# A change to a kernel

A Trainium2 kernel in raw Bass. Each change is traced through the code before it is run; then its result is given, and at the end why.

## The inputs

From the reference program:

~~~python
D_MODEL = 1024
BATCH = 1
SEQ = 512
DEPTH = 2
CHUNK = 64
EPS = 1e-6
PLE_DIM = 256
D_FF = 2816
FFN_RES = 0.5
N_EVEN = (DEPTH + 1) // 2
N_ODD = DEPTH // 2
GLA_HEADS = 4
GLA_V = D_MODEL // 2
GLA_DV = GLA_V // GLA_HEADS
GLA_QK = GLA_V // 2
GLA_DK = GLA_QK // GLA_HEADS
GLA_RANK = 16
GLA_GATE_TEMP = 16.0
LRU_WIDTH = D_MODEL // 2
LRU_BLOCKS = 8
LRU_BW = LRU_WIDTH // LRU_BLOCKS
CONV_W = 4
LRU_C = 8.0
MIX0_SPLITS = [int(c) for c in np.cumsum([GLA_QK, GLA_QK, GLA_V, GLA_V, GLA_RANK, LRU_WIDTH])]
MIX0_COLS = 2 * GLA_QK + 2 * GLA_V + GLA_RANK + 2 * LRU_WIDTH
MIX0_OUT = GLA_V + LRU_WIDTH
HG_DK = 128
HG_HEADS = D_MODEL // HG_DK
HG_DV = 128
HG_K = HG_HEADS * HG_DK
HG_V = HG_HEADS * HG_DV
MIX1_SPLITS = [HG_K, 2 * HG_K, 2 * HG_K + HG_V]
MIX1_COLS = 2 * HG_K + 2 * HG_V
MLA_HEADS = 8
QK_NOPE_DIM = 64
QK_ROPE_DIM = 32
V_HEAD_DIM = 64
Q_LORA_RANK = 256
KV_LORA_RANK = 128
QK_HEAD_DIM = QK_NOPE_DIM + QK_ROPE_DIM
D_ATTN = MLA_HEADS * V_HEAD_DIM
def setup_inputs(seed=0):
    out = dict(first_inputs(seed))
    for name, value in second_inputs(seed + 1).items():
        if name != "x":
            out[name + "_2"] = value
    return out
def setup_inputs(seed=0):
    import zlib
    import numpy as np
    out = dict(_drawn_inputs(seed))
    spreads = {}
    factors = {'ple_norm': 4.833,
     'gla_gate_bias': 3.187,
     'gla_head_norm': 2.734,
     'lru_conv_b': 2.976,
     'lru_ba': 8.0,
     'lru_bx': 8.0,
     'hgrn_lb_logits': 8.0,
     'hgrn_head_norm': 2.746,
     'norm2_w_2': 2.731,
     'b_ada_2': 3.376,
     'q_a_norm_w_2': 8.0,
     'kv_a_norm_w_2': 8.0,
     'q_nope_norm_w_2': 8.0,
     'q_pe_norm_w_2': 8.0,
     'k_nope_norm_w_2': 8.0,
     'k_pe_norm_w_2': 8.0,
     'conv_b_2': 8.0,
     'd_skip_2': 3.068,
     'ssd_norm_w_2': 4.032}
    for name, (base, spread) in spreads.items():
        noise = np.random.default_rng([zlib.crc32(name.encode()), seed]).standard_normal(out[name].shape)
        drawn = base * np.exp(spread * noise) if base else spread * noise
        out[name] = __import__('jax').numpy.asarray(drawn.astype(out[name].dtype))
    for name, factor in factors.items():
        out[name] = (out[name] * factor).astype(out[name].dtype)
    return out
~~~

## The kernel

This version passes the check below. Parts that the changes do not touch are left out, as marked.

~~~python
import numpy as np
from contextlib import ExitStack
import concourse.bass as bass
from concourse import mybir
F32 = mybir.dt.float32
F32R = mybir.dt.float32r
I32 = mybir.dt.int32
ALU = mybir.AluOpType
ACT = mybir.ActivationFunctionType
AX = mybir.AxisListType
MUL, ADD, SUB, MAX, MIN = ALU.mult, ALU.add, ALU.subtract, ALU.max, ALU.min
D, S, NF, FT, EPS = 1024, 512, 2816, 22, 1e-6
# ... lines 13 to 34 left out
class Engine:
    def __init__(self, e):
        self.e, self.seen, self.prev, self.side = e, {}, None, []
    def wait_ge(self, sig, key):
        if self.e is None:
            return
        v = sig.value[key]
        if self.seen.get(sig.sem.name, 0) < v:
            self.seen[sig.sem.name] = v
            self.e.wait_ge(sig.sem, v)
# ... lines 45 to 49 left out
    def dma(self, dst, src):
        return self.issue(lambda e: e.dma_start(dst, src))
    def beside(self, chain):
        self.side.append(chain)
        return chain
    def advance(self):
        for c in list(self.side):
            if next(c, 0) == 0 and c in self.side:
                self.side.remove(c)
    def finish(self, chain):
        while chain in self.side:
            self.advance()
class Scalar(Engine):
    def f(self, out, in_, func, **kw):
        return self.issue(lambda e: e.activation(out, in_, func, **kw))
class Vector(Engine):
    def tt(self, out, a, b, op):
        return self.issue(lambda e: e.tensor_tensor(out, a, b, op))
    def ts(self, out, a, s1, op0, s2=None, op1=None):
        if op1 is None:
            return self.issue(lambda e: e.tensor_scalar(out, a, s1, None, op0))
        return self.issue(lambda e: e.tensor_scalar(out, a, s1, s2, op0, op1))
    def stt(self, out, a, s, b, op0, op1):
        return self.issue(lambda e: e.scalar_tensor_tensor(out=out, in0=a, scalar=s, in1=b, op0=op0, op1=op1))
    def copy(self, out, a):
        return self.issue(lambda e: e.tensor_copy(out, a))
    def recip(self, out, a):
        return self.issue(lambda e: e.reciprocal(out, a))
    def scan(self, out, m, a):
        return self.issue(lambda e: e.tensor_tensor_scan(out, m, a, 0.0, MUL, ADD))
    def rmin(self, out, a):
        return self.issue(lambda e: e.tensor_reduce(out, a, AX.X, MIN))
    def rsum(self, out, a):
        return self.issue(lambda e: e.tensor_reduce(out, a, AX.X, ADD))
    def turn_squares(self, out, a):
        return self.issue(lambda e: e.transpose(out, a))
    def set(self, out, v):
        return self.issue(lambda e: e.memset(out, v))
    def select(self, out, pattern, base, mult, op, fill):
        return self.issue(lambda e: e.affine_select(out=out, in_=out, compare_op=op, fill=fill, base=base,
                                                    pattern=pattern, channel_multiplier=mult))
class Tensor(Engine):
    def mm(self, out, l, r, start=True, stop=True):
        return self.issue(lambda e: e.matmul(out, l, r, start=start, stop=stop, skip_group_check=True))
    def tr(self, out, in_, ident):
        return self.issue(lambda e: e.transpose(out, in_, ident))
    def three(self, out, hi, lo, a_h, a_l, start, stop):
        self.mm(out, lo, a_h, start, False)
        self.mm(out, hi, a_l, False, False)
        return self.mm(out, hi, a_h, False, stop)
INS = ['x', 'p', 'ffn_norm', 'ffn_w1', 'ffn_w3', 'ffn_w2', 'mix_norm', 'ple_norm', 'ple_proj', 'ple_gate',
       'final_norm', 'm0_w_in', 'gla_gate_up', 'gla_gate_bias', 'gla_head_norm', 'lru_conv_w', 'lru_conv_b',
       'lru_wa', 'lru_ba', 'lru_wx', 'lru_bx', 'lru_lambda', 'm0_w_out', 'm1_w_in', 'hgrn_lb_logits',
       'hgrn_head_norm', 'm1_w_out', 'c_2', 'positions_2', 'norm1_w_2', 'norm2_w_2', 'w_ada_2', 'b_ada_2',
       'w_in_2', 'q_a_norm_w_2', 'w_q_up_2', 'kv_a_norm_w_2', 'w_kv_up_2', 'q_nope_norm_w_2',
       'q_pe_norm_w_2', 'k_nope_norm_w_2', 'k_pe_norm_w_2', 'conv_w_2', 'conv_b_2', 'dt_bias_2', 'a_log_2',
       'd_skip_2', 'ssd_norm_w_2', 'w_out_2', 'w_gate_up_2', 'w_down_2', 'inv_freq']
STAGES = [("ffn", 0, 0), ("mix0",), ("ffn", 0, 1), ("ple", 0), ("ffn", 1, 0), ("mix1",), ("ffn", 1, 1),
          ("ple", 1), ("final",), ("mix2", 0), ("ffn2", 0), ("mix2", 1), ("ffn2", 1)]
NEXT = dict(zip(STAGES, [*STAGES[1:], None]))
BEFORE = dict(zip(STAGES[1:], STAGES))
SHIFTED = {3: (0, 1, 2), 4: (3, 4, 5), 5: (6, 7)}
ADDED = {2: (0,), 3: (1, 2), 4: (3,), 5: (4, 5), 6: (6,)}
ADDED_LATE = {2: (0,), 3: (1, 2), 4: (3,), 5: (4,), 6: (5,)}
DEFERRED = ("ffn", "mix0", "mix1", "ple")
FIRST = {"ffn": [("w1", 0), ("w1", 1), ("w3", 0)], "ffn2": [("w1", 0), ("w1", 1)], "mix0": [("lr", 0), ("k", 0), ("k", 1)],
# ... lines 116 to 125 stand in the diff
BETWEEN = [("xb", 4), ("xb", 5), ("xb", 6), ("xb", 7), ("z", 2), ("z", 3)]
TURNED = [(0,), (1,), (2,), (3,), (4, 5), (6, 7), (), ()]
def parts_of(s):
    if WOVEN[s]:
        return (range(0, 7), ((0, 8), (8, 6))), (range(7, 11), ((14, 8),))
    return (range(0, 11), ((0, 8), (8, 8), (16, 6))),
def rounds(s):
    left = None
    def rest():
        yield "part", *left, 3
        yield "part", *left, 2
        yield "joined", *left, 0
    for js, ks in parts_of(s):
        for j in js:
            for w in ("w1", "w3"):
                if (w, j) in WOVEN[s]:
                    for p in PARTS:
                        yield "part", w, j, p
                    if left:
                        yield from rest()
                    yield "part", w, j, 7
                    yield "joined", w, j, 1
                    left = w, j
                    continue
                yield "run", w, 2 * j, 0
                if left:
                    yield from rest()
                    left = None
                    yield "run", w, 2 * j + 1, 0
                    yield "post", w, 2 * j, 0
                else:
                    yield "post", w, 2 * j, 0
                    yield "run", w, 2 * j + 1, 0
                yield "post", w, 2 * j + 1, 0
        for m in range(4):
            for k in ks:
                for a in range(2):
                    yield "out", k, 2 * m + a, (k == ks[0]) + 2 * (k == ks[-1]) + 4 * (ks[-1][0] + ks[-1][1] == FT)
                    if left:
                        yield from rest()
                        left = None
def build(nc, I, out):
    with ExitStack() as ctx:
        off = [nc.sbuf_base + (-nc.sbuf_base) % 64]
        def place(name, shape, dt, o):
            return nc.alloc_sbuf_tensor_at(name, shape, dt, offset=o)
        def sb(name, shape, dt=F32, alias=None):
            n = 4 * int(np.prod(shape[1:]))
            o = off[0] if alias is None else alias
            if alias is None:
                off[0] += n + (-n) % 32
            return place(name, shape, dt, o), o
        x, _ = sb("x", [128, 8, S])
        hh, o_h = sb("hh", [128, 8, S], F32R)
        hl, o_l = sb("hl", [128, 8, S], F32R)
        sp, _ = sb("sp", [128, 16, S], F32, o_h)
        ar, o_a = sb("ar", [128, 2 * FT, S])
        uh, _ = sb("uh", [128, FT, S], F32R, o_a)
        ul, _ = sb("ul", [128, FT, S], F32R, o_a + FT * S * 4)
        ch, _ = sb("ch", [128, 8, S], F32R, o_a)
        cl, _ = sb("cl", [128, 8, S], F32R, o_a + 8 * S * 4)
        raw = [sb(f"raw{i}", [128, 2048])[0] for i in range(RAW)]
        wh = [sb(f"wh{i}", [128, 1024], F32R)[0] for i in range(SUBS)]
        wl = [sb(f"wl{i}", [128, 1024], F32R)[0] for i in range(SUBS)]
        VT, _ = sb("VT", [128, 3 * 128])
        identr, _ = sb("ident", [128, 128], F32R)
        ident = identr[:, :].bitcast(F32)
        ones, _ = sb("ones", [128, 128])
        quarter, _ = sb("quarter", [128, 128])
        above, _ = sb("above", [128, 128], F32R)
        turns, _ = sb("turns", [128, 2, 4, 16])
        rowv, _ = sb("rowv", [128, 144])
        R, _ = sb("R", [128, S])
        sq = [sb(f"sq{i}", [128, S])[0] for i in range(2)]
        acc, _ = sb("acc", [128, S])
# ... lines 201 to 203 left out
        adab, _ = sb("ada", [128, 512])
        adaq, _ = sb("adaq", [128, 64])
        mod, _ = sb("mod", [128, 96])
        G, _ = sb("G", [128, 8])
        small, _ = sb("small", [128, 160])
# ... lines 209 to 240 left out
        hi_part, squared, curved = signal("hi_part"), signal("squared"), signal("curved")
# ... lines 242 to 245 left out
        def chunk(key, names, kt, width, pieces, parts):
            n = len(chunks)
            chunks.append((kt, width, pieces))
            for i, (nm, pt) in enumerate(zip(names, parts)):
                c, w, t0, tn = pt if len(pt) == 4 else (*pt, 0, kt)
                G_of[(key, *nm)] = n_mm[0]
                order.append(("mm", n_mm[0], n, c, w, t0, tn))
# ... lines 253 to 265 left out
        def plan_ada(n):
            for _ in range(n):
# ... lines 268 to 270 left out
                chunks.append((8, 256, [(0, I['w_ada_2'][l][:, c * 256:c * 256 + 256])]))
                order.append(("ada", i, n))
                tail[n] = (ada_summed, i)
                ada_at.append(n_mm[0])
                if i % 8 == 7:
                    ada_due[max(n_mm[0] + 1, 5)] = i
        def plan_ffn(key, w1, w3, w2):
            at = {}
            for what, w, i, p in rounds(key):
                j = i if what in ("part", "joined") else i // 2
                if what in ("part", "run", "out"):
                    if (w, j) not in at:
                        at[w, j] = len(chunks)
                        kt, move = 8, (w1 if w == "w1" else w3)[:, 256 * j:256 * j + 256] if what != "out" else None
                        if what == "out":
                            kt, move = w[1], w2[128 * w[0]:128 * (w[0] + w[1]), 256 * j:256 * j + 256]
                        chunks.append((kt, 256, [(0, move)]))
                    n = at[w, j]
                    tail[n] = (lo_split, n_mm[0])
                    if what == "part":
                        G_of[(key, w, j, "part", p)] = n_mm[0]
                        part_of[n_mm[0]] = key, w, j, p
                        order.append(("mm", n_mm[0], n, p, 0, 0, 0))
                    else:
                        G_of[(key, "w2", w[0], i) if what == "out" else (key, w, i)] = n_mm[0]
                        order.append(("mm", n_mm[0], n, 128 * (i % 2), 128, 0, chunks[n][0]))
                    n_mm[0] += 1
                plan_ada(ADA_AFTER[key].get((what, w, i), 0))
        for st in STAGES:
            if st[0] == "ffn":
# ... lines 301 to 335 left out
            elif st[0] == "ffn2":
# ... lines 337 to 341 left out
        def raw_view(n):
            kt, width, _ = chunks[n]
            return raw[n % RAW][:, 0:kt * width].rearrange("p (t n) -> p t n", t=kt)
        room, before, halves, filled = {}, {}, [0], {}
# ... lines 346 to 357 left out
        for g, (s, w, j, p) in part_of.items():
# ... lines 359 to 362 left out
        for o in order:
            if o[0] == "ada":
                lo_order.append((max(due[last], 2), last, 1, o))
            else:
                last = o[1]
                lo_order.append((due[last], last, 0, o))
        for g, (s, w, j, p) in part_of.items():
            at_part = {c: due[G_of[(s, w, j, "part", c)]] for c in (1, 3, 4, 5)}
            if p == 1:
                lo_order.append((due[g], g, 1, ("mix", 7, part_of[g], shape[g][0])))
            elif p == 4:
                lo_order.append((due[g] + 1, -3, 0, ("mix", 6, part_of[g], shape[g][0])))
                lo_order.append((due[g] + 1, -1, 0, ("mix", 5, part_of[g], shape[g][0])))
            elif p == 3:
                late = at_part[3] - 2 <= at_part[5]
                lo_order.append((max(at_part[3] - 2, at_part[5]), g if late else -2, 1, ("mix", 3, part_of[g], shape[g][0])))
# ... lines 379 to 396 left out
        woven_at = {}
        for st in STAGES:
            for i, (w, j) in enumerate(sorted(WOVEN.get(st, ()), key=lambda c: (c[1], c[0]))):
                woven_at[st, w, j] = i
        def first_of(s):
            return min(g for k, g in G_of.items() if k[0] == s)
        def h_end(s):
            names = {"ffn": ("w3", 21), "ffn2": ("w3", 21), "mix0": ("xg", 3), "mix1": ("g", 7), "ple": ("gate", 7), "mix2": ("z", 3)}
# ... lines 405 to 410 left out
        for l in range(2):
            shift_of[G_of[(("ffn2", l), "w1", 0)]] = (("ffn2", l), 0)
            for q in range(4):
                shift_of[G_of[(("mix2", l), "T", q)]] = (("mix2", l), 4 * (q // 2))
        def end_of(s):
            return max(g for k, g in G_of.items() if k[0] == s)
        vec_at, vec_moves, vec_rows = {}, [], [0, 128, 256]
        def vec(name, tile, src=None, n=None, pieces=None):
# ... lines 419 to 421 left out
            for dst, s in pieces or [((0, n, 0, 128), src)]:
                vec_moves.append((tile, V[p + dst[0]:p + dst[1], tile, dst[2]:dst[3]], s))
# ... lines 424 to 459 left out
        def u_high(s, t):
            return uh[:, t - 14 if WOVEN[s] and t > 13 else t, :]
        def u_low(s, t):
            return ul[:, t if not WOVEN[s] or t > 13 else low_slot[t], :]
# ... lines 464 to 477 left out
        def apart():
            for _ in range(4):
                yield 1
        bank_of = {}
        class Banks:
            def __init__(self, pe):
                self.pe, self.turn, self.held, self.kept = pe, 0, set(), {}
            def take(self, key, hold=False, freed=None):
                while self.turn % 8 in self.held:
# ... lines 487 to 504 left out
        def left_of(key):
            return (left(key), key)
        def pe_program(e):
# ... lines 508 to 516 left out
            def weights(g, k=4):
# ... lines 518 to 520 left out
                hi, lo, _ = split_views(g)
# ... lines 522 to 525 left out
            def freed(s, name):
                if name[0] == "out":
                    return (x_new, (s, name[1]))
                if s[0] in ("ffn", "ffn2") and name[0] == "w3":
                    return (worked, (s, "gv", name[1]))
            def begin(s, names, ah, al, key, ks=range(8)):
                for _ in slices_of(s, names, ah, al, key, ks):
                    pass
            def slices_of(s, names, ah, al, key, ks):
                bs = []
                for k in ks:
                    a_h, a_l = tile(ah, k), tile(al, k)
                    for i, n in enumerate(names):
                        g = G_of[(s, *n)]
                        if i == len(bs):
                            step(g)
                            begun.add(g)
                            bs.append(banks.take((s, *n), True, freed(s, n)))
# ... lines 544 to 647 left out
            def opened(s, names):
                gs = [G_of[(s, *n)] for n in names]
                bs = []
                for g, n in zip(gs, names):
                    step(g)
                    begun.add(g)
                    bs.append(banks.take((s, *n), True, freed(s, n)))
# ... lines 655 to 673 left out
            def enter(s):
# ... lines 675 to 677 left out
                if s[0] in DEFERRED:
# ... lines 679 to 687 left out
                    if s == STAGES[0]:
# ... lines 689 to 691 left out
                        product(s, ("w3", 1), hh, hl, (s, "h"), True)
                        begun.add(G_of[(s, "w3", 1)])
# ... lines 694 to 710 left out
            def output():
                for t in range(8):
                    while t not in shown:
# ... lines 714 to 723 left out
            def woven_part(s, w, j, p):
# ... lines 725 to 728 left out
                elif p == 4:
                    banks.take((s, "Y", w, j), True)
                b = ps((s, "X" if p in (1, 6, 7) else "Y", w, j))
# ... lines 732 to 753 left out
                elif p == 2:
                    banks.drop((s, "Y", w, j))
            def out_run(s, nxt, k0, kt, t, p):
# ... lines 757 to 771 left out
                if p & 6 == 6 and nxt is None:
                    shown.append(t)
            def emptied_by(s, p, t):
                return (worked, (s, "turned", p & 4, t)) if s[0] == "ffn" else (x_new, (s, t)) if p & 4 else (worked, (s, "first", t))
            def ffn(s, nxt):
                chain = None
                for what, w, i, p in rounds(s):
                    if what == "run":
                        product(s, (w, i), hh, hl, (s, "h"))
                    elif what == "part":
                        woven_part(s, w, i, p)
                    elif what == "out":
# ... lines 784 to 831 left out
            def mix0(s, nxt):
# ... lines 833 to 841 left out
                def decay():
# ... lines 843 to 847 left out
                    for _ in range(6):
# ... lines 849 to 932 left out
            def mix1(s, nxt):
# ... lines 934 to 936 left out
                def decay(g):
                    for _ in range(11):
                        yield 1
                dec = []
                for t in range(8):
                    product(s, ("z", t), hh, hl, h)
                    if t % 4 == 3:
                        dec.append(pe.beside(decay(t // 4)))
# ... lines 945 to 1018 left out
            def mix2(s, nxt):
# ... lines 1020 to 1278 left out
                for _ in slices:
                    pass
                out_product(s, nxt, False, mixed_h, mixed_l)
            def constants():
# ... lines 1283 to 1288 left out
                for _ in range(6):
# ... lines 1290 to 1301 left out
            for _ in range(4):
# ... lines 1303 to 1314 left out
            for _ in range(14):
# ... lines 1316 to 1319 left out
            for i, s in enumerate(STAGES):
                if i == 1:
                    pe.finish(con)
                {"ffn": ffn, "ffn2": ffn, "mix0": mix0, "mix1": mix1, "mix2": mix2, "ple": ple, "final": final}[s[0]](s, NEXT[s])
        def act_program(e):
# ... lines 1325 to 1327 left out
            def step(g):
                while at[0] < len(hi_order) and due[hi_order[at[0]]] <= g:
                    i = hi_order[at[0]]
                    at[0] += 1
                    hi, _, src = split_views(i)
# ... lines 1333 to 1365 left out
            def norm_tile(s, t):
                name, i = {"ffn": lambda: ("ffn_norm", 16 * s[1] + 8 * s[2]), "mix0": lambda: ("mix_norm", 0),
# ... lines 1368 to 1395 left out
            def modulated(s, sh, t):
# ... lines 1397 to 1402 left out
                else:
                    act.wait_ge(*((formed, (s, "h0", t)) if t < 7 else (used, G_of[(s, "w1", 1)])))
# ... lines 1405 to 1413 left out
            def enter(s):
# ... lines 1415 to 1417 left out
                if s[0] in DEFERRED:
                    begin(s, names[:2])
                    if s == STAGES[0]:
                        step(1)
                        next(con)
                        product(s, "w3", 1)
                        begun.add(G_of[(s, "w3", 1)])
# ... lines 1425 to 1432 left out
                        for c in range(2):
                            act.wait_ge(formed, (s, "pt", c))
                            act.f(ch[:, c, :], ps((s, "pt", c))[:, :], ACT.Copy).then_inc(hi_part, (s, "p", c))
                    product(s, *names[2])
                    begun.add(G_of[(s, *names[2])])
                    act.wait_ge(formed, ("al", s))
                    act.f(R[:, :], ps(("al", s))[:, :], ACT.Copy).then_inc(left(("al", s)), ("al", s))
                    return
                if s[0] == "mix2":
                    entered(s)
                    return
                begin(s, names)
                for t in range(8):
                    if t == 5:
                        step(G_of[(s, "w1", 1)])
                    modulated(s, 3, t)
                act.f(R[:, :], ps(("al", s))[:, :], ACT.Copy).then_inc(left(("al", s)), ("al", s))
            def output():
                bufs = [T1[0], T1[1], T3[0], T3[1], sq[0], sq[1], acc, R]
                for t in range(8):
                    while t not in shown:
                        yield 1
                    if t < 6:
                        yield 1
                    if t == 7:
                        act.wait_ge(formed, ("res", "half"))
                        key = ("res", "half")
                        act.f(bufs[t][:, 0:256], ps(key)[:, 0:256], ACT.Copy).then_inc(left(key), key)
                    elif t % 2 or t == 6:
                        act.wait_ge(formed, ("res", t))
                        act.f(bufs[t][:, :], ps(("res", t))[:, :], ACT.Copy).then_inc(left(("res", t)), ("res", t))
            shown = []
            def gated(s, w, t):
                a = t % 2
                if w == "w3":
                    act.wait_ge(worked, (s, "gv", t))
                    act.f(u_high(s, t), T3[a][:, :], ACT.Copy).then_inc(hi_part, (s, "u", t))
                elif (w, t // 2) in WOVEN[s]:
                    if s[0] == "ffn":
                        act.wait_ge(worked, (s, "gate", t))
                    else:
                        act.wait_ge(*((worked, (s, "odd", w, t // 2)) if a else left_of((s, "Y", w, t // 2))))
                    act.f(T1[a][:, :], T1[a][:, :], ACT.Silu).then_inc(curved, (s, "g", t))
                elif s[0] == "ffn":
                    act.wait_ge(*left_of((s, "w1", t)))
                    act.f(T1[a][:, :], T1[a][:, :], ACT.Silu).then_inc(curved, (s, "g", t))
                elif t < 2:
                    act.wait_ge(*left_of((s, "w1", t)))
                    act.wait_ge(*left_of((s, "c")))
                    act.f(T1[a][:, :], T1[a][:, :], ACT.Silu, bias=t8[4][:, a:a + 1]).then_inc(curved, (s, "g", t))
                else:
                    act.wait_ge(used, G_of[(s, "w1", t)])
                    act.wait_ge(worked, (s, "gv", t - 2))
                    act.f(T1[a][:, :], ps((s, "w1", t))[:, :], ACT.Silu).then_inc(left((s, "w1", t)), (s, "w1", t))
            def differences(s):
                for _ in range(1 if s[0] == "ffn" else 4):
                    yield 1
                for some in ((0, 2), (1, 3)):
                    for c in some:
                        act.wait_ge(worked, (s, "diff", c))
                        act.f(diff_h[:, c, :, :], diff[:, c, :, :], ACT.Copy).then_inc(hi_part, (s, "diff", c))
                    yield 1
            def woven_part(s, w, j, p):
                g = G_of[(s, w, j, "part", p)]
                step(g)
                act.advance()
# ... lines 1499 to 1504 stand in the diff
                    act.wait_ge(used, g)
                    act.f(pq[:, 256:S], b[:, 0:256], ACT.Copy).then_inc(curved, (s, "p16", w, j))
                elif p == 7:
                    act.wait_ge(used, g)
                    act.f(acc[:, 0:256], b[:, 0:256], ACT.Copy).then_inc(left((s, "X", w, j)), (s, "X", w, j))
            def ffn(s, nxt):
                if WOVEN[s]:
                    act.beside(differences(s))
                chain, later = None, []
                for what, w, i, p in rounds(s):
                    if what == "run":
                        product(s, w, i)
# ... lines 1517 to 1535 stand in the diff
                                shown.append(i)
                enter(nxt)
                if nxt is None:
                    act.finish(chain)
            def out_product(s, nxt, rest=False):
                if not rest:
                    begin(s, [("out", 0), ("out", 1)])
                for t in range(8):
                    product(s, "out", t)
                    if t == 0:
                        step(G_of[(s, "out", 1)])
                    after(nxt, t)
                enter(nxt)
            def ple(s, nxt):
                added = ADDED_LATE if nxt[0] == "final" else ADDED
                normed = norm_tile if nxt[0] in DEFERRED else gained
                for k in range(8):
                    product(s, "gate", k)
                    if k == 7:
                        for t in range(2):
                            normed(nxt, t)
                    act.wait_ge(*left_of((s, "gate", k)))
                    act.f(A(16 + k), T3[k % 2][:, :], ACT.Sigmoid).then_inc(curved, (s, "g", k))
                    for t in added.get(k, ()):
                        squares(nxt, t)
                normed(nxt, 2)
                if nxt[0] == "final":
                    squares(nxt, 6)
                    normed(nxt, 3)
                    squares(nxt, 7)
                else:
                    squares(nxt, 7)
                    normed(nxt, 3)
                if nxt[0] == "final":
                    step(G_of[(normed_by(nxt), "T", 0)])
                for t in range(4, 8):
                    normed(nxt, t)
                enter(nxt)
            def final(s, nxt):
                entered(nxt)
                act.wait_ge(formed, ("al", s))
                act.f(R[:, :], ps(("al", s))[:, :], ACT.Copy).then_inc(left(("al", s)), ("al", s))
            def part(key, src, dst):
                act.f(dst, src, ACT.Copy).then_inc(hi_part, key)
            def mix0(s, nxt):
                Gc = sm[:, 0:16].rearrange("p (j c) -> p j c", j=2)
                kdt = A(8, 2).rearrange("p a n -> p (a n)").rearrange("p (b n) -> p b n", b=4)
                bufs = [T1[0], T1[1], T3[0], T3[1]]
                for n in (("lr", 0), ("k", 0), ("k", 1)):
                    product(s, *n)
                def decay():
                    w2 = A(0, 2)
                    for j in range(2):
                        act.wait_ge(formed, (s, "gate", j))
                        act.f(A(j), ps((s, "gate", j))[:, :], ACT.Abs, bias=col("gla_gate_bias", j)).then_inc(curved, (s, "abs", j))
                    yield 1
                    act.own()
                    act.f(w2, w2, ACT.Exp, scale=-1.0).then_inc(curved, (s, "exp"))
                    act.own()
                    act.f(w2, w2, ACT.Ln, bias=1.0).then_inc(curved, (s, "ln"))
                    yield 1
                    yield 1
                    for j in range(2):
                        act.wait_ge(worked, (s, "scan", 1))
                        act.f(Gc[:, j, :], A(16 + j).rearrange("p (c n) -> p c n", n=64)[:, :, 63], ACT.Exp,
                              scale=1 / 16).then_inc(curved, (s, "gc", j))
# ... lines 1602 to 1700 left out
            def mix1(s, nxt):
# ... lines 1702 to 1739 left out
                for t in range(8):
                    product(s, "z", t)
                    if t % 4 == 3:
                        dec.append(act.beside(decay(t // 4)))
# ... lines 1744 to 2047 left out
            def split(g, half):
                hi, _, src, key = slices(g, half)
# ... lines 2050 to 2073 left out
            for i, s in enumerate(STAGES):
                if i == 1:
                    act.finish(con)
                {"ffn": ffn, "ffn2": ffn, "mix0": mix0, "mix1": mix1, "mix2": mix2, "ple": ple, "final": final}[s[0]](s, NEXT[s])
        def dve_program(e):
# ... lines 2079 to 2082 left out
            def shifted(g, some=None):
                s, first = shift_of[g]
                n, _, _, t0, tn = shape[g]
                w, rows, o = (256, some, 24) if s[0] == "ffn2" else (424, range(t0, t0 + tn), 0)
                src = raw_view(n)
                dve.wait_ge(raw_in[n % RAW], n)
                for t in rows:
                    k = first + t
                    shift = mod[:, 48 * s[1] + o + k:48 * s[1] + o + k + 1]
                    if k == 0:
                        dve.wait_ge(*left_of(("ada", 47 if s[1] else 23)))
                        if s[0] == "ffn2":
                            dve.wait_ge(formed, (("mix2", s[1]), "row"))
                        elif s[1]:
                            dve.wait_ge(formed, (("ffn2", 0), "c"))
# ... lines 2098 to 2102 left out
            def chunk_turned():
                i = unturned.pop()
# ... lines 2105 to 2110 left out
            def step(g):
                waiting = list(unturned)
# ... lines 2113 to 2115 left out
            def mixed_weights(dst, chunk, n):
                s, w, j, _ = chunk
# ... lines 2118 to 2128 left out
            def split_ahead(g):
# ... lines 2130 to 2138 left out
                while at[0] < len(lo_order) and lo_order[at[0]][0] <= g:
# ... lines 2140 to 2147 left out
                    else:
                        _, i, n = o
# ... lines 2150 to 2165 left out
                        unturned.append(i)
# ... lines 2167 to 2196 left out
            def norm_tile(s, t):
                name, i = {"ffn": lambda: ("ffn_norm", 16 * s[1] + 8 * s[2]), "mix0": lambda: ("mix_norm", 0),
# ... lines 2199 to 2263 left out
            def enter(s):
# ... lines 2265 to 2267 left out
                if s[0] in DEFERRED:
# ... lines 2269 to 2286 left out
                    if s == STAGES[0]:
                        product(s, "w3", 1)
                        begun.add(G_of[(s, "w3", 1)])
# ... lines 2290 to 2298 left out
                step(G_of[(s, "w1", 1)])
                dve.wait_ge(formed, (s, "c"))
                dve.rsum(t8[4][:, 0:2], ps((s, "c"))[:, 0:256].rearrange("p (a n) -> p a n", a=2)).then_inc(left((s, "c")), (s, "c"))
            def output():
                bufs = [T1[0], T1[1], T3[0], T3[1], sq[0], sq[1], acc, R]
                for t in range(8):
                    while t not in shown:
# ... lines 2306 to 2316 left out
            def silu_done(s, t):
                plain = s[0] == "ffn2" and t > 1 and ("w1", t // 2) not in WOVEN[s]
                dve.wait_ge(*(left_of((s, "w1", t)) if plain else (curved, (s, "g", t))))
# ... lines 2320 to 2322 left out
            def run_done(s, w, t):
                a = t % 2
                if w == "w1":
                    if s[0] == "ffn" or t < 2:
                        dve.wait_ge(used, G_of[(s, "w1", t)])
                        dve.wait_ge(*left_of(("al", s)))
                        dve.tt(T1[a][:, :], ps((s, "w1", t))[:, :], R[:, :], MUL).then_inc(left((s, "w1", t)), (s, "w1", t))
                    return
                dve.wait_ge(used, G_of[(s, "w3", t)])
# ... lines 2332 to 2334 left out
                dve.tt(T3[a][:, :], ps((s, "w3", t))[:, :], T1[a][:, :], MUL).then_inc(worked, (s, "gv", t))
                low_gated(s, t)
            def joined(s, w, j, a):
                t = 2 * j + a
                to = (T1 if w == "w1" else T3)[a][:, :]
                y = ps((s, "Y", w, j))
                dve.wait_ge(*((worked, (s, "gv", t - 2)) if w == "w1" else (lo_part, (s, "u", t - 2))))
# ... lines 2342 to 2345 left out
                else:
                    dve.wait_ge(used, G_of[(s, w, j, "part", 2)])
                    dve.wait_ge(curved, (s, "p16", w, j))
                    dve.tt(to, y[:, :], sq[woven_at[s, w, j] % 2][:, :], ADD).then_inc(left((s, "Y", w, j)), (s, "Y", w, j))
            def gated(s, w, t):
                to = (T1 if w == "w1" else T3)[t % 2][:, :]
                done = (worked, (s, "odd", w, t // 2)) if t % 2 else left_of((s, "Y", w, t // 2))
                dve.wait_ge(*done)
                if w == "w1":
                    dve.tt(to, to, R[:, :], MUL).then_inc(worked, (s, "gate", t))
                else:
                    silu_done(s, t)
                    dve.tt(to, to, T1[t % 2][:, :], MUL).then_inc(worked, (s, "gv", t))
            def differences(s):
                if s[0] == "ffn2":
# ... lines 2361 to 2378 left out
                yield 1
                for some in ((0, 2), (1, 3)):
                    for c in some:
                        dve.wait_ge(worked, (s, "diff", 3))
                        dve.wait_ge(hi_part, (s, "diff", c))
                        dve.tt(diff_l[:, c, :, :], diff[:, c, :, :], diff_h[:, c, :, :].bitcast(F32), SUB).then_inc(lo_part, (s, "diff", c))
                    yield 1
            def added(s, nxt, t, p):
                dve.wait_ge(used, end_run(s, t, p))
                b = ps((s, "o", p & 4, t))
                key = (x_new, (s, t)) if p & 4 else (worked, (s, "first", t))
                if s[0] == "ffn":
                    dve.tt(T1[t % 2][:, :], b[:, :], R[:, :], MUL).then_inc(worked, (s, "turned", p & 4, t))
                    x_free(s, t)
                    dve.own()
                    dve.stt(x[:, t, :], T1[t % 2][:, :], 0.5, x[:, t, :], MUL, ADD).then_inc(*key)
                    return
                x_free(s, t)
                f = mod[:, 48 * s[1] + 40 + t:48 * s[1] + 41 + t]
                if not p & 4 or nxt or t < 7:
                    dve.stt(x[:, t, :], b[:, :], f, x[:, t, :], MUL, ADD).then_inc(*key)
                    return
                dve.stt(x[:, t, 0:256], b[:, 0:256], f, x[:, t, 0:256], MUL, ADD).then_inc(x_new, (s, "half"))
                dve.stt(x[:, t, 256:S], b[:, 256:S], f, x[:, t, 256:S], MUL, ADD).then_inc(*key)
            def end_run(s, t, p):
                return G_of[(s, "w2", parts_of(s)[-1 if p & 4 else 0][1][-1][0], t)]
            def out_run(s, nxt, k0, kt, t, p):
                step(G_of[(s, "w2", k0, t)])
                dve.advance()
                if p & 4 and nxt and nxt[0] == "mix2":
                    for q in {(2, 0, 1): (0,), (3, 0, 0): (1, 2), (3, 0, 1): (3,)}.get((t // 2, 0 if k0 in (14, 16) else k0, t % 2), ()):
                        shifted(G_of[(nxt, "T", q)])
            def ffn(s, nxt):
                if WOVEN[s]:
                    token = dve.beside(differences(s))
                    if s[0] == "ffn":
                        next(token)
                        next(token)
                chain, later = None, []
                def settle():
                    for c in list(later):
                        c[0] -= 1
                        if c[0] == 0:
                            later.remove(c)
                            if c[1] == "low":
                                low_gated(s, c[2])
                            else:
                                gated(s, *c[1:])
                                if c[1] == "w3":
                                    later.append([2, "low", c[2]])
                for what, w, i, p in rounds(s):
                    if what == "run":
                        product(s, w, i)
                    elif what == "part":
                        step(G_of[(s, w, i, "part", p)])
                        dve.advance()
                    if what in ("part", "post"):
                        settle()
                    if what == "post":
                        run_done(s, w, i)
                    elif what == "joined":
                        joined(s, w, i, p)
                        if w == "w3" or s[0] == "ffn":
                            later.append([1, w, 2 * i + p])
                    elif what == "out":
                        if p & 5 == 5 and i == 0:
                            if nxt is None:
# ... lines 2446 to 2455 stand in the diff
                            after(nxt, i)
                            if nxt is None:
                                shown.append(i)
                enter(nxt)
                if nxt is None:
                    dve.finish(chain)
            def out_product(s, nxt, gate=None, rest=False):
                if nxt[0] == "ffn2":
                    gains(nxt, "norm2", 4).then_inc(worked, (nxt, "G"))
                if not rest:
                    begin(s, [("out", 0), ("out", 1)])
                for t in range(8):
                    product(s, "out", t)
                    dve.wait_ge(used, G_of[(s, "out", t)])
                    x_free(s, t)
                    b = ps((s, "out", t))
                    if gate:
                        dve.stt(x[:, t, :], b[:, :], gate(t), x[:, t, :], MUL, ADD).then_inc(x_new, (s, t))
                    else:
                        dve.tt(x[:, t, :], b[:, :], x[:, t, :], ADD).then_inc(x_new, (s, t))
                    if t == 0:
                        step(G_of[(s, "out", 1)])
                    after(nxt, t)
                    if nxt[0] == "ffn2" and t in SHIFTED:
                        shifted(G_of[(nxt, "w1", 0)], SHIFTED[t])
                enter(nxt)
            def ple(s, nxt):
                added = ADDED_LATE if nxt[0] == "final" else ADDED
                def add(t):
                    dve.wait_ge(formed, (s, "pj", t))
                    dve.wait_ge(curved, (s, "g", t))
                    dve.tt(A(16 + t), ps((s, "pj", t))[:, :], A(16 + t), MUL).then_inc(left((s, "pj", t)), (s, "pj", t))
                    dve.own()
                    x_free(s, t)
                    dve.tt(x[:, t, :], x[:, t, :], A(16 + t), ADD).then_inc(x_new, (s, t))
                if nxt[0] == "final":
                    to = normed_by(nxt)
                    gains(to, "norm1", 1).then_inc(worked, (to, "G0"))
                    dve.own()
                    dve.tt(G[:, :], G[:, :], cols("final_norm", 0, 8), MUL).then_inc(worked, (to, "G"))
                    dve.stt(f2, cols("final_norm", 0, 8), 1.0, cols("final_norm", 0, 8), MUL, MUL).then_inc(worked, (nxt, "f2", 0))
                    dve.own()
                    dve.ts(f2, f2, EPS, ADD).then_inc(worked, (nxt, "f2", 1))
                    dve.own()
                    dve.ts(f2[:, 7:8], f2[:, 7:8], 1 / D, MUL).then_inc(worked, (nxt, "f2"))
                normed = norm_tile if nxt[0] in DEFERRED else gained
                for k in range(8):
                    product(s, "gate", k)
                    if nxt[0] == "final" and 2 < k < 6:
                        shifted(G_of[(to, "T", k - 3)])
                    if k == 7:
                        normed(nxt, 0)
                    dve.wait_ge(used, G_of[(s, "gate", k)])
                    dve.wait_ge(*left_of(("al", s)))
                    if k > 1:
                        dve.wait_ge(curved, (s, "g", k - 2))
                    dve.tt(T3[k % 2][:, :], ps((s, "gate", k))[:, :], R[:, :], MUL).then_inc(left((s, "gate", k)), (s, "gate", k))
                    for t in added.get(k, ()):
                        add(t)
                    for t in added.get(k, ()):
                        add_square(nxt, t)
                normed(nxt, 1)
                if nxt[0] == "final":
                    add(6)
                add(7)
                if nxt[0] == "final":
                    add_square(nxt, 6)
# ... lines 2523 to 2730 left out
            def mix1(s, nxt):
# ... lines 2732 to 2735 left out
                def decay(g):
                    ts = range(4 * g, 4 * g + 4)
                    z4, w4 = A(16 + 4 * g, 4), A(8 + 4 * g, 4)
                    for _ in range(4):
# ... lines 2740 to 2768 left out
                for t in range(8):
                    product(s, "z", t)
                    scaled_out(s, ("z", t), A(16 + t))
                    if t % 4 == 3:
                        dec.append(dve.beside(decay(t // 4)))
# ... lines 2774 to 2852 left out
            def mix2(s, nxt):
# ... lines 2854 to 3182 left out
                while next(ssd, 0):
# ... lines 3184 to 3288 left out
            for i, s in enumerate(STAGES):
                if i == 1:
                    dve.finish(con)
                {"ffn": ffn, "ffn2": ffn, "mix0": mix0, "mix1": mix1, "mix2": mix2, "ple": ple, "final": final}[s[0]](s, NEXT[s])
        def pool_program(e):
# ... lines 3294 to 3314 left out
            def roots(s):
                if s is not None:
                    pool.wait_ge(*((worked, ("tk", s)) if s[0] in ("mix2", "ffn2") else left_of(("tm", s))))
                    power(rtok, tk, 4, ("rtok", s))
            def inputs(s):
# ... lines 3320 to 3322 left out
                pool.wait_ge(used, G_of[(BEFORE[s], "w2", *((14, 0) if WOVEN[BEFORE[s]] else (0, 7)))])
# ... lines 3324 to 3403 left out
            def ffn(s, nxt):
# ... lines 3405 to 3418 left out
            for s in STAGES:
                {"ffn": ffn, "ffn2": ffn, "mix0": mix0, "mix1": mix1, "mix2": mix2, "ple": ple, "final": final}[s[0]](s, NEXT[s])
        def sp_program(e):
            sp_q = Engine(e)
            def send(n):
# ... lines 3424 to 3426 left out
                for c, src in pieces:
                    if len(src.shape) == 2:
                        moves.append((v[:, :, c:c + src.shape[1]], src.rearrange("(t p) n -> p t n", p=128)))
                    else:
                        w, n_h = src.shape[1] * src.shape[2], src.shape[2]
                        for t in range(kt):
                            moves.append((v[:, t, c:c + w].rearrange("p (h n) -> p h n", n=n_h), src[128 * t:128 * t + 128]))
# ... lines 3434 to 3483 left out
~~~

## The check

Each version is built for the chip and then run in the instruction-level simulator with its race detector on. The run must end, and the outputs must be finite and agree with the reference within bounds. A version can fail by a data race, a semaphore race, a deadlock, NaN or inf, wrong values, a read of memory that it has not written, or a refusal by the build. The simulator fills memory that was never written with NaN and refuses most reads of bytes that still belong to an earlier tile.

## Change 1, to the kernel above

~~~diff
--- before.py
+++ after.py
@@ -116,10 +116,13 @@
          "mix1": [("z", 0), ("z", 1), ("z", 2)], "ple": [("gate", 0), ("gate", 1), ("gate", 2)],
          "mix2": [("T", 0)]}
 FFNS = (("ffn", 0, 0), ("ffn", 0, 1), ("ffn", 1, 0), ("ffn", 1, 1), ("ffn2", 0), ("ffn2", 1))
-WOVEN = {s: {("w3", 2), *((w, j) for j in range(3, 11) for w in ("w1", "w3"))} - {("w3", 10)} for s in FFNS}
+WOVEN = {s: {("w3", 2), *((w, j) for j in range(3, 11) for w in ("w1", "w3"))} - {("w3", 10), *([("w3", 6)] if s != ("ffn2", 1) else [])} for s in FFNS}
 PARTS = (1, 4, 6, 5)
-ADA_AFTER = {s: {("out", k, t): 1 + (s[0] == "ffn" and (k, t) in (((0, 8), 3), ((8, 6), 5))) for k in ((0, 8), (8, 6)) for t in (1, 3, 5, 7)}
-             for s in FFNS[:5]}
+ADA_AFTER = {s: {("post", "w3", 13): 1,
+                 **{("out", k, t): 1 + (s[0] == "ffn2" and (k, t) in (((8, 6), 1), ((8, 6), 3), ((0, 8), 5), ((0, 8), 7)))
+                    for k in ((0, 8), (8, 6)) for t in (1, 3, 5, 7) if (k, t) != ((0, 8), 1)}} for s in FFNS[:5]}
+for s in FFNS[:4]:
+    ADA_AFTER[s]["post", "w3", 21] = 1
 ADA_AFTER[FFNS[5]] = {}
 SHARE = {1: (0, 0), 5: (0, 0), 3: (0, 0), 2: (1, 0), 4: (1, 1), 6: (1, 1), 7: (0, 1)}
 MOVING = {5: 0, 6: 1, 7: 2, 4: 3}
@@ -1499,6 +1502,9 @@
                 pq = sq[woven_at[s, w, j] % 2]
                 b = ps((s, "X", w, j))
                 if p == 1:
+                    two_before = [c for c, n in woven_at.items() if c[0] == s and n == woven_at[s, w, j] - 2]
+                    for _, w0, j0 in two_before:
+                        act.wait_ge(*left_of((s, "Y", w0, j0)))
                     act.wait_ge(used, g)
                     act.f(pq[:, 0:256], b[:, 0:256], ACT.Copy).then_inc(curved, (s, "p1", w, j))
                 elif p == 6:
@@ -1517,19 +1523,22 @@
                     elif what == "part":
                         woven_part(s, w, i, p)
                     if what in ("part", "post"):
-                        while later:
-                            gated(s, *later.pop(0))
+                        for c in list(later):
+                            c[0] -= 1
+                            if c[0] == 0 or what == "post":
+                                later.remove(c)
+                                gated(s, *c[1:])
                     if what == "post":
                         gated(s, w, i)
                     elif what == "joined":
-                        later.append((w, 2 * i + p))
+                        later.append([2, w, 2 * i + p])
                     elif what == "out":
                         if nxt is None and p & 5 == 5 and i == 0:
                             chain = act.beside(output())
                         step(G_of[(s, "w2", w[0], i)])
                         act.advance()
                         while later:
-                            gated(s, *later.pop(0))
+                            gated(s, *later.pop(0)[1:])
                         if p & 6 == 6:
                             after(nxt, i)
                             if nxt is None:
@@ -2446,10 +2455,9 @@
                                 chain = dve.beside(output())
                             elif nxt[0] == "mix2":
                                 gains(nxt, "norm1", 1).then_inc(worked, (nxt, "G"))
+                        while later:
+                            settle()
                         out_run(s, nxt, *w, i, p)
-                        settle()
-                        while later and p & 2:
-                            settle()
                         if p & 2:
                             added(s, nxt, i, p)
                         if p & 6 == 6:
~~~

### Trace

1. Hunks in order.
- `WOVEN` loses `("w3", 6)` for every feed-forward stage except `("ffn2", 1)`. Columns 12 and 13 become plain runs, and `woven_at` and `sq` parity shift after it.
- `ADA_AFTER` moves sites: `("post","w3",13)`, `("post","w3",21)`, none at `((0,8),1)`, and doubles in `("ffn2",0)`. It touches raw chunks, `adab`/`adaq` and `ada_due`.
- ACT `woven_part` gains a wait on the Y release of the chunk two before, ahead of writing `pq`.
- ACT's `later` entries carry a count of 2 and are flushed at a post or an out.
- DVE drains `later` before `out_run` instead of after it.

2. Ada count. `-1` sites and doubles must still make 48, since `("ada", 47 if s[1] else 23)` is waited for.
- Each ffn has post13 (1), seven out sites (7) and post21 (1), so 9. Four stages give 36.
- `("ffn2",0)` has 1 + 7 + 4 = 12, total 48.
- The old total was 4·10 + 8 = 48.
- Both post keys must be yielded. `rounds` yields `"post", w, 2*j+1` for j = 6 in the five stages because w3,6 is plain there, and for j = 10 because w3,10 is plain.
- The first 24 end in the third ffn, before `("mix2",0)`. Entries 36..47 end at `((8,6),7)` of `("ffn2",0)`, before `("mix2",1)`.

3. Groups of eight. Does a double straddle an `i % 8 == 7` boundary, so that `adaq` is refilled at once?
- Stage 0: 7 at `((8,6),7)`, 8 at post21.
- Stage 1, from 9: 15 at `((0,8),7)`, 16 at `((8,6),7)`.
- Stage 2, from 18: 23 at `((8,6),5)`.
- Stage 3, from 27: 31 at `((0,8),5)`.
- `("ffn2",0)`, from 36: 37,38 at `((8,6),1)`, 39 alone at `((0,8),3)`, 40,41 at `((8,6),3)`, 42,43, 44, 45,46, 47.
- No double straddles. The handling of 7 falls on `n_mm[0] + 1`, part 4 of w1,7. The old plan put 47 at the same kind of place, so a woven part is not new ground for it. The bank code for it is left out.

4. `rounds` at j = 6, non-final stage. w1,6 gives parts 1,4,6,5, the rest of w3,5 (3, 2, joined 0), part 7, joined 1. Then run w3,12; part 3, part 2, joined(w1,6,0); run w3,13; post 12; post 13. `left` is None, so the outs carry no rest. PE, ACT and DVE all walk this one generator, so the new shape reaches all of them, and it is the shape of j = 10.

5. Does DVE have everything it needs at post 12?
- joined(w1,6,1) queues [1,w1,13] in ffn, handled at part 3. joined(w1,6,0) queues [1,w1,12], handled by `settle()` at post 12 before `run_done`.
- `silu_done` then waits `(curved,(s,"g",12))`.
- ACT: joined(w1,6,1) has count 2, part 3 makes 1, part 2 issues gated(w1,13). joined(w1,6,0) is flushed by `what == "post"` at post 12, before `gated(s,"w3",12)`. The Silu waits on DVE's `gate` 12 (ffn) or on left Y (ffn2), both issued earlier by DVE. The w3 copy waits `gv` 12, which needs that Silu, the w3,12 product and `lo_part` of u10. No cycle.

6. T3[0] at that point holds u10. joined(w3,5,0) gives DVE gated at part 7, then [2,"low",10], which reaches 0 at part 2. ACT's gated(w3,10) has count 2: part 7 makes 1, part 3 makes 0. DVE's low step at part 2 thus finds ACT's copy issued at part 3, and `run_done` at post 12 follows on DVE. The inside of `low_gated` is left out; its signals are the ones `joined` waits for.

7. General woven trip, w3,j then w1,j+1.
- Odd column: ACT's entry goes 1 at part 1 and 0 at part 4. DVE multiplies at part 1 and runs its low step at part 6, so ACT's part 4 waits only for DVE's part 1, and DVE's part 6 for ACT's part 4.
- Even column: joined in the rest; DVE multiplies at part 7 and ACT copies at the next part 1; the low step falls at the next part 4. This closes without a cycle.
- For ffn2 w1 even, Silu is issued at the part 1 after w3's part 7, while DVE needs it at the part 7 after that. This closes too.

8. Does the later gating uncover `acc[:, 0:256]`? ACT writes it at part 7 and DVE reads it in joined a = 1. The next write is at the next part 7. ACT's odd entry is issued at part 4 of that next chunk and waits `odd`, `gate` or `gv`, each after the read. For w1,6 the entry is issued at part 2, well before w1,7's part 7.

9. Does it uncover `sq`? Chunk n+2 part 1 writes `sq[n%2]`. ACT's even entry for n is joined within n+1, has count 1 after part 7, and is issued only after the part 1 copy. The old cover is gone there. The added `act.wait_ge(*left_of((s, "Y", w0, j0)))` is met by DVE's `tt(to, y, sq...)` completion. Indices are now w3,5 = 6, w1,6 = 7, w1,7 = 8, w3,7 = 9; two before w1,7 is w3,5 and two before w3,7 is w1,6, the true last users of each buffer. Both joins precede in DVE's order and need only parts already issued, so no hang. Part 6 writes the other half after the same wait.

10. Last woven chunk is now index 14, so it uses `sq[0]`. The post-20 flush makes ACT wait `gate` 20 or left Y of w1,10 before any squares for the next stage, so the parity shift leaves nothing exposed.

11. DVE's drain before `out_run`. Where w3,6 is plain, `later` is empty: low 10 ended at part 2, low 11 earlier, w1,12 at post 12. For `("ffn2",1)`, out 0 finds [1,w3,13]: three settles give gated, then low 13, waiting for ACT's u13. ACT does `step(out 0)` first, then pops gated(w3,13). A cycle would need ACT's step to wait for a split DVE issues only in its own step for out 0. Of the splits, used-signals of earlier products need only earlier ones. A raw slot's earlier tenant lies RAW chunks back. The exact `due` values are left out, but that stage has no ada chunks to crowd the ring. [1,w3,12] at out 1 runs alike.
The `while later` loop ends, since a w3 entry yields one low entry and no more.

12. Upper tiles: `u_high(s,14)` maps to slot 0, read by out (0,8). ACT reaches it after `wait_ge(used, g)` for parts of w1,7, later than those outs on PE; the Trainium skill's TensorE page says matmuls complete in program order. PSUM: the w3,12 and w3,13 banks are released by `gv`, as `freed` names, produced with no PE work later than run w3,13.

13. Weighing. No fault found. The riskiest new access is ACT's overwrite of `sq` at part 1 under the delayed gating, closed by the added Y wait. The remaining doubt is the left-out scheduling of raw slots and the ada bank inside woven parts of ffn. The forecast is that the version should pass.

Verdict before the run: it passes the check (chance of passing: 77 in 100).

### Result

The version passed the check. It also gave the right result on a Trainium2 chip.

## Why change 1 passed

A near version failed with a data race:

~~~text
RaceCondition: Single-core race (core 0)
WRITE(sq0_75) without proper synchronization with prior op READ(sq0_75) which is DVE instruction #108, but this WRITE is only synchronized with DVE instructions through #104.
Prior Instruction I-25907 : DVE TensorTensor wait:S[weights_used]>=21 out=[dt.float32@T30_81_set:[[512, 128], [1, 512]]] in=[dt.float32@ps0_set:[[512, 128], [1, 512]], dt.float32@sq0_75_set:[[512, 128], [1, 512]]] op=AluOpType.add  update:S[emptied0]++1
[cut]
~~~

From that version to this one:

~~~diff
--- before.py
+++ after.py
@@ -119,7 +119,9 @@
 WOVEN = {s: {("w3", 2), *((w, j) for j in range(3, 11) for w in ("w1", "w3"))} - {("w3", 10), *([("w3", 6)] if s != ("ffn2", 1) else [])} for s in FFNS}
 PARTS = (1, 4, 6, 5)
-ADA_AFTER = {s: {("post", "w3", 13): 1, ("post", "w3", 21): 1,
-                 **{("out", k, t): 1 + (s[0] == "ffn2" and (k, t) in (((8, 6), 1), ((0, 8), 5), ((0, 8), 7)))
+ADA_AFTER = {s: {("post", "w3", 13): 1,
+                 **{("out", k, t): 1 + (s[0] == "ffn2" and (k, t) in (((8, 6), 1), ((8, 6), 3), ((0, 8), 5), ((0, 8), 7)))
                     for k in ((0, 8), (8, 6)) for t in (1, 3, 5, 7) if (k, t) != ((0, 8), 1)}} for s in FFNS[:5]}
+for s in FFNS[:4]:
+    ADA_AFTER[s]["post", "w3", 21] = 1
 ADA_AFTER[FFNS[5]] = {}
 SHARE = {1: (0, 0), 5: (0, 0), 3: (0, 0), 2: (1, 0), 4: (1, 1), 6: (1, 1), 7: (0, 1)}
@@ -1501,4 +1503,7 @@
                 b = ps((s, "X", w, j))
                 if p == 1:
+                    two_before = [c for c, n in woven_at.items() if c[0] == s and n == woven_at[s, w, j] - 2]
+                    for _, w0, j0 in two_before:
+                        act.wait_ge(*left_of((s, "Y", w0, j0)))
                     act.wait_ge(used, g)
                     act.f(pq[:, 0:256], b[:, 0:256], ACT.Copy).then_inc(curved, (s, "p1", w, j))
~~~

The place most likely to break is the reuse of `sq`. `joined` on DVE reads `sq[woven_at[s, w, j] % 2]`, and ACT overwrites that buffer at part 1 of the woven chunk two places later. Before the change, ACT emptied `later` at part 7. The Silu or u copy of the even column there waited on a DVE result that follows the read. With a count of 2, part 7 only brings the entry to 1, and at the next part 1 `woven_part` writes `pq` before the entry is issued. That cover is therefore gone.

The rule comes from the code and the message: a write needs a wait that covers the last DVE read. `act.wait_ge(*left_of((s, "Y", w0, j0)))` supplies it, since `left((s, "Y", ...))` is incremented by the very `tt` that reads `sq`.

The near version lacks those lines. Its message shows a DVE add of `ps0` and `sq0` into `T30`, updating `emptied0`, which is the even `joined` of a w3 chunk. The write was ordered only through DVE #104, while the read is #108; the printed part does not name the writer, but the code and the added lines point to ACT's copy into `pq`. The chunk is not named; likely it is w3,2, index 0, overwritten at part 1 of w3,3, index 2. The near version also has different ada sites, which do not touch `sq`.

The trace in hindsight. Step 9 decided it: it found the cover lost by the later gating and closed it with the added Y wait, and its indices (w3,5 = 6, w1,6 = 7, w1,7 = 8, w3,7 = 9) recount correctly for the five stages where w3,6 is plain; in `("ffn2", 1)` w3,6 is 8 and w1,7 is 9, and the added wait computes its chunk from `woven_at` there too. Step 10's "Last woven chunk is now index 14" holds for five stages; in `("ffn2", 1)`, which keeps w3,6, there are 16 woven chunks and the last is index 15, on `sq[1]`. The ada totals (4·9 + 12 = 48) and groups recount. Steps 3, 6 and 11 rested partly on left-out lines: the ada bank handling, `low_gated` and the `due` values. The passing run and the correct chip result settle those doubts for this version.

To carry over. When work on one engine is deferred, list the buffer reads on other engines that its waits also covered, and check that each later overwrite of a rotating buffer still follows a wait that covers the last reader of that buffer.
